# A change to a kernel

A Trainium2 kernel in raw Bass. Each change is traced through the code before it is run; then its result is given, and at the end why.

## The inputs

From the reference program:

~~~python
D_MODEL = 2048
BATCH = 1
SEQ = 256
DEPTH = 2
DEC_BATCH = 8
DEC_SEQ = 1
PAST_LEN = 2048
PAGE_SIZE = 128
HEAD_DIM = 128
N_MIX_HEADS = D_MODEL // HEAD_DIM
N_MEM_HEADS = 4
N_SELF_HEADS = N_MIX_HEADS - N_MEM_HEADS
KV_A = 2
G_A = N_SELF_HEADS // KV_A
KV_B = 4
G_B = N_SELF_HEADS // KV_B
IDX_HEADS = 16
IDX_DIM = 64
TOPK_MAX = 256
N_MEM = 256
N_GROUPS = 4
EXPERTS_PER_GROUP = 4
N_EXPERTS = N_GROUPS * EXPERTS_PER_GROUP
TOP_IN_GROUP = 2
D_EXPERT = D_MODEL // 4
Q_BLOCK = 128
N_A_LAYERS = (DEPTH + 1) // 2
N_B_LAYERS = DEPTH // 2
DN_ALPHA = (2 * DEPTH) ** 0.25
DN_BETA = (8 * DEPTH) ** -0.25
LN_EPS = 1e-5
NEG_INF = -1e30
FORGET_BIAS = 4.0
QS = N_SELF_HEADS * HEAD_DIM
QM = N_MEM_HEADS * HEAD_DIM
KA = KV_A * HEAD_DIM
KB = KV_B * HEAD_DIM
QI = IDX_HEADS * IDX_DIM
SPLIT_A = (QS, QS + KA, QS + 2 * KA, QS + 2 * KA + QI, QS + 2 * KA + QI + IDX_DIM,
           QS + 2 * KA + QI + IDX_DIM + IDX_HEADS)
COLS_A = SPLIT_A[-1] + QM
COLS_B = SPLIT_B[-1] + QM
~~~

The reference program's inputs, by name, type and shape:

~~~text
x_prompt: float32 [1, 256, 2048]
x_sample: float32 [8, 1, 2048]
mem_prompt: float32 [1, 256, 2048]
cache_a_k: float32 [1, 160, 128, 2, 128]
cache_a_v: float32 [1, 160, 128, 2, 128]
cache_a_ik: float32 [1, 160, 128, 64]
cache_b_k: float32 [1, 160, 128, 4, 128]
cache_b_v: float32 [1, 160, 128, 4, 128]
cache_b_lf: float32 [1, 160, 128, 12]
cache_mem_k: float32 [2, 8, 256, 4, 128]
cache_mem_v: float32 [2, 8, 256, 4, 128]
page_table: int32 [8, 16]
w_in_a: float32 [1, 2048, 3664]
w_in_b: float32 [1, 2048, 3084]
b_f: float32 [1, 12]
w_mem_kv: float32 [2, 2048, 1024]
w_o: float32 [2, 2048, 2048]
ln1_g: float32 [2, 2048]
ln1_b: float32 [2, 2048]
ln2_g: float32 [2, 2048]
ln2_b: float32 [2, 2048]
w_r1: float32 [2, 2048, 4]
b_r1: float32 [2, 4]
w_r2: float32 [2, 4, 2048, 4]
b_r2: float32 [2, 4, 4]
w_gate: float32 [2, 16, 2048, 512]
w_up: float32 [2, 16, 2048, 512]
w_down: float32 [2, 16, 512, 2048]
~~~

## The kernel

This version passes the check below. Parts that the changes do not touch are left out, as marked.

~~~python
import concourse.bass as bass
from concourse import mybir
from contextlib import ExitStack
import numpy as np
F32 = mybir.dt.float32
BF16 = mybir.dt.bfloat16
I32 = mybir.dt.int32
ALU = mybir.AluOpType
ACT = mybir.ActivationFunctionType
AX = mybir.AxisListType
P = 128
D = 2048
KC = D // P
SEQ = 256
NB = 8
T = SEQ + NB
# ... lines 17 to 20 left out
H = 12
# ... lines 22 to 32 left out
QUADS = NE // 4
MAX_EXTRA = 2 * T // (CAP + 1)
MAX_QUADS = QUADS + -(-MAX_EXTRA // 4)
# ... lines 36 to 38 left out
N_ITEMS = 9
ROW_BANKS = [4, 5, 6, 0, 1, 2, 3, 4, 5]
# ... lines 41 to 118 left out
        before = self.used[s]
# ... lines 120 to 139 left out
def step_kernel(nc, i, o):
    with ExitStack() as ctx:
        sems = {}
        def S(name):
            if name not in sems:
                sems[name] = ctx.enter_context(nc.semaphore(name))
            return sems[name]
# ... lines 147 to 149 left out
        X = sb("X", KC * T)
        AT = sb("AT", KC * T)
        consts = sb("consts", NC_CONST)
        params = sb("params", 132)
        lnp, rbias, fbias = params[:, 0:128], params[0:20, 128:130], params[0:H, 130:131]
# ... lines 155 to 158 left out
        B = [ctx.enter_context(nc.psum_tensor(f"bank{k}", [P, 512], F32)) for k in range(8)]
        def cst(name, rows=P, lo=0):
            a, n = CONST[name]
            return consts[lo:lo + rows, a:a + n]
        ident = cst("ident")
        def ar(at, n, rows=P):
            return arena[0:rows, at:at + n]
        Xc = [X[:, c * T:(c + 1) * T] for c in range(KC)]
        Ac = [AT[:, c * T:(c + 1) * T] for c in range(KC)]
# ... lines 168 to 172 left out
        for layer in range(2):
# ... lines 174 to 178 left out
            def place(n, rows=P):
                nonlocal at
                at += n
                assert at <= ARENA, at
                return ar(at - n, n, rows)
            a.qT = place(H * T)
            a.IK = ar(0, IK_EARLY * PAGES * 64)
# ... lines 186 to 237 left out
            a.st = place(16)
            a.ov = [a.ovs, a.S[:, 0:512]]
            lay.append(a)
        M = Lay()
        at = 0
        M.xtok = ar(at, 3 * D)
# ... lines 244 to 249 stand in the diff
        M.xsT = AT[:, 0:KC * 2 * P]
        M.ys = ar(at, D)
        M.rest = [ar(at + 512 * k, 512) for k in range(4)]; at += D
        M.sel = ar(at, 3 * P).bitcast(BF16); at += 3 * P
        M.sg = ar(at, 6 * P); at += 6 * P
        M.ex = ar(at, 512); at += 512
        M.hh = ar(at, 512); at += 512
        M.hT = ar(at, 512); at += 512
        M.sq = [ar(at + T * k, T) for k in range(4)]
        M.rstd = ar(at + 4 * T, T)
        M.ind = ar(at, (ENTRIES - NE) * NE * CHUNKS)
        assert (ENTRIES - NE) * NE * CHUNKS <= 3 * T
        M.gt = [ar(at + (3 + k) * T, T) for k in range(2)]; at += 5 * T
        M.sh = ar(at, T); at += T
        M.sqs = ar(at, T); at += T
        M.fix = ar(at, T); at += T
        M.gain = ar(at, 512); at += 512
        M.ab = ar(at, KC); at += KC
        M.lb = ar(at, 4, 20); at += 4
        M.lgT = ar(at, T, 20); at += T
        M.lg = ar(at, 60); at += 60
        M.a4 = [ar(at + 12 * k, 12) for k in range(10)]; at += 120
        M.w16 = [ar(at + 48 * k, 48) for k in range(4)]; at += 192
        M.c1 = [ar(at + 3 * k, 3) for k in range(12)]; at += 36
        M.cnt = ar(at, 16); at += 16
        M.fl = [ar(at + 64 * k, 64) for k in range(4)]; at += 256
        M.LB = ar(at, ENTRIES); at += ENTRIES
        M.LE = ar(at, ENTRIES); at += ENTRIES
        M.d3 = ar(at, 12); at += 12
        M.g3 = ar(at, 12); at += 12
        M.no = ar(at, 8); at += 8
        assert at <= ARENA, at
# ... lines 282 to 287 left out
        for layer in range(2):
# ... lines 289 to 299 left out
        def arrived(eng, layer, name, k=0):
# ... lines 301 to 303 left out
        def leave(mm, layer, name, k=0):
            mm.then_inc(free(layer, units[layer][name, k][0]), 1)
        def left(eng, layer, name, k=0):
# ... lines 307 to 312 left out
        def load_pages(eng, regs, sem, b, first, n, cache, dst):
            w = min(n, 8)
            for g in range(first, first + n, w):
                eng.reg_load(regs[0:w], ptab[0:1, b * PAGES + g:b * PAGES + g + w])
                for k in range(w):
                    page = eng.snap(regs[k], min_val=0, max_val=N_POOL - 1)
                    eng.dma_start(dst(g + k), cache[bass.ds(page, 1)].rearrange("a p w -> (a p) w")).then_inc(sem, 16)
# ... lines 320 to 336 left out
        def _(sp):
            def small_loads():
                sp.dma_start(consts[:, P:], i["consts"][:, P:]).then_inc(S("consts_in"), 16)
# ... lines 340 to 344 left out
                sp.dma_start(fbias[:, :], i["b_f"][0].rearrange("(a b) -> a b", b=1)).then_inc(S("bias_in"), 16)
            pregs = [sp.alloc_register(f"page{k}") for k in range(8)]
            def pages(sem, b, first, n, cache, dst):
                load_pages(sp, pregs, sem, b, first, n, cache, dst)
            def wload(layer, s, w, half, c0, n, at=0, width=None):
# ... lines 350 to 353 left out
                dst = ring[s][:, 0:k * width].rearrange("p (c f) -> p c f", f=width)[:, :, at:at + n]
                sp.dma_start(dst, rows[:, c:c + k, c0:c0 + n]).then_inc(full(layer, s), 16)
            for layer in range(2):
# ... lines 357 to 361 left out
                if layer == 1:
                    sp.wait_ge(S("route_done_l0"), 1)
                    n_quad = sp.value_load(nquad[0:1, 0:1], min_val=QUADS, max_val=MAX_QUADS)
                    waited = set()
                for name, k, n_dma in plan(layer):
                    s, _, _, before = units[layer][name, k]
                    if before:
                        sp.wait_ge(free(layer, s), before)
                    elif layer == 1:
                        n0, _, u0 = moe_at[0]
                        sp.wait_ge(free(0, s), n_quad * 4 + u0[s])
# ... lines 373 to 378 left out
                    elif name == "x":
                        if k == 0:
                            sp.dma_start(consts[:, 0:P], i["consts"][:, 0:P]).then_inc(full(layer, s), 16)
# ... lines 382 to 389 left out
                    elif name == "mem":
                        sp.dma_start(t[:, :].rearrange("p (a d) -> p a d", a=2),
# ... lines 392 to 396 left out
                    elif name in ("qi", "q", "kv", "qm"):
                        c0 = {"qi": QI_AT, "q": 0, "kv": col_kv, "qm": col_qm}[name]
                        wload(layer, s, win, k % 2, c0 + 512 * (k // 2), 512)
                        if (layer, name, k) == (0, "q", 3):
                            sp.dma_start(lay[0].S[NB:P, 0:L1], i["alibi"][NB:P, :]).then_inc(full(layer, s), 16)
# ... lines 402 to 405 left out
                    elif name == "ik":
                        sp.wait_ge(S("table_in"), 16)
# ... lines 408 to 421 left out
                    elif name in ("mk", "mv"):
                        c = i["cache_mem_k" if name == "mk" else "cache_mem_v"][layer]
                        for b in range(4):
                            sp.dma_start(t[:, b * 1024:(b + 1) * 1024].rearrange("p (a w) -> p a w", a=2),
                                         c[4 * k + b].rearrange("(a p) h d -> p a (h d)", p=P))\
                              .then_inc(full(layer, s), 16)
                    elif name == "r":
                        sp.dma_start(t[0:16, 0:512], i["w_r1"][layer].rearrange("(c p) j -> c (p j)", p=P))\
                          .then_inc(full(layer, s), 16)
                        for g in range(4):
                            sp.dma_start(t[16 + 16 * g:32 + 16 * g, 0:512],
                                         i["w_r2"][layer, g].rearrange("(c p) j -> c (p j)", p=P))\
                              .then_inc(full(layer, s), 16)
                sp.wait_ge(S("mixed"), 12 * layer + 1)
                for k, w in enumerate(("ln1_g", "ln1_b")):
                    sp.dma_start(M.gain[k:P:32, :], i[w][layer].rearrange("(q f) -> q f", q=4)).then_inc(S("gain_rows"), 16)
                wg, wu, wd = (i[n][layer] for n in ("w_gate", "w_up", "w_down"))
                def quad_loads(it, experts):
                    for k in range(24):
                        s, _, freed = moe_unit(layer, k, it)
                        sp.wait_ge(free(layer, s), freed - 1)
# ... lines 443 to 450 left out
                        sp.dma_start(ring[s][:, :].rearrange("p (g f) -> p g f", g=1), src).then_inc(full(layer, s), 16)
                with sp.Fori(0, QUADS) as it:
                    quad_loads(it, [it * 4 + k for k in range(4)])
                sp.wait_ge(S(f"route_done_l{layer}"), 1)
                n_all = sp.value_load(nquad[0:1, 0:1], min_val=QUADS, max_val=MAX_QUADS)
                with sp.If(n_all > QUADS):
                    with sp.Fori(QUADS, n_all) as it:
# ... lines 458 to 463 stand in the diff
            for layer in range(2):
                a = lay[layer]
                if layer == 0:
                    pool.memset(a.QIz, 0.0).then_inc(S("zeroed"), 1)
                    pool.wait_ge(S("ix_rows_copied"), 5)
                else:
                    pool.wait_ge(S("ln_out"), 2 * KC)
# ... lines 471 to 476 left out
        def _(pe):
# ... lines 478 to 481 left out
            def release(layer, name, k=0):
                leave(pe.transpose(B[4 - (name == "mem")][0:32, 0:32], ident[0:32, 0:32], ident[0:32, 0:32]), layer, name, k)
            def turn_chunk(t, width, at, bank=0):
# ... lines 485 to 487 left out
                for g in range(2):
                    mm = pe.transpose(B[bank + n % 4][:, g * P:(g + 1) * P], t[:, g * width + at:g * width + at + P], ident)
                mm.then_inc(S("rows_turned"), 1)
            def turn_x():
                for k in range(4):
                    t = arrived(pe, 0, "x", k)
                    if k == 0:
                        bump("rows_turned")
                        for c in range(KC):
                            mm = pe.transpose(B[5][:, c * NB:(c + 1) * NB], t[0:NB, 1024 + c * P:1024 + (c + 1) * P],
                                              ident[0:NB, 0:NB])
# ... lines 499 to 502 left out
            def turn_memory(layer, x):
# ... lines 504 to 506 left out
                if 1 <= x <= 8:
                    t = ring[units[layer]["mem", 0][0]]
                    for c in (2 * x - 2, 2 * x - 1):
                        turn_chunk(t, D, c * P, 4)
            def slab(layer, name, k, src, n_tok, beside=None, ready=None):
# ... lines 512 to 514 left out
                for half in range(2):
                    u = arrived(pe, layer, name, 2 * k + half)
                    for f in range(4):
                        for c in range(8):
                            if ready is not None and f == 0:
                                pe.wait_ge(S("ln_out"), ready + 8 * half + c + 1)
# ... lines 521 to 580 left out
            def indexer(a):
# ... lines 582 to 586 left out
                def turn_keys(x):
# ... lines 588 to 595 left out
                    if x == 8:
                        t = arrived(pe, 0, "ln")
                        pe.transpose(B[1][:, 0:P], t[:, 0:P], ident).then_inc(free(0, units[0]["ln", 0][0]), 1)
# ... lines 599 to 708 left out
            def sample_scores(layer, a):
# ... lines 710 to 788 left out
                pe.transpose(B[6][0:NB, 0:P], a.epn, ident).then_inc(S("s_turned"), 1)
# ... lines 790 to 910 left out
            def squares(layer, cs):
                for c in cs:
                    pe.wait_ge(S("ln_square"), 32 * layer + c + 1)
                    pe.matmul(B[1][:, 0:T], cst("mean"), M.sq[c % 4], start=(c == 0), stop=(c == KC - 1))\
                      .then_inc(S("ln_square_used"), 1)
            def part_sum(bank, c, x):
                g = 32 * (c % 4)
                mm = pe.matmul(bank[g:g + 32, 0:T], cst("mean")[:, 0:32], x, start=(c < 4), stop=(c >= 12))
                if c == KC - 1:
                    mm.then_inc(S("ln_part"), 1)
            def whole_sum(bank, part, n):
                pe.wait_ge(S("ln_part_copied"), n)
                pe.matmul(bank[:, 0:T], cst("row_mean").broadcast_to((P, P)), part, start=True, stop=True)\
                  .then_inc(S("ln_whole"), 1)
            def raw_logits(layer, cs):
                for c in cs:
                    pe.wait_ge(S("ln_scaled"), KC * layer + c + 1)
                    mm = pe.matmul(B[2][:, 0:T], wr[:, 20 * c:20 * c + P], Xc[c], start=(c == 0), stop=(c == KC - 1))
                return mm
            def layer_norm(layer, n_quad):
                for c in range(KC):
                    pe.wait_ge(S(f"scatter_added_l{layer}"), n_quad * 32 + (c + 1))
                    part_sum(B[0], c, Xc[c])
                for c in range(KC):
                    pe.wait_ge(S("ln_square"), 32 * layer + 16 + c + 1)
                    part_sum(B[1], c, Ac[c])
                whole_sum(B[6], M.sh, 3 * layer + 2)
                whole_sum(B[2], M.sqs, 3 * layer + 3)
            def router_sums(layer):
                pe.wait_ge(S("wr_copied"), layer + 1)
                for c in range(KC):
                    g = 16 * layer + c
                    mm = pe.matmul(B[7][0:20, 0:2], wr[:, 20 * c:20 * c + 20], lnp[:, g:g + 33:32],
                                   start=(c == 0), stop=(c == KC - 1))
                mm.then_inc(S("router_sums"), 1)
            def mix(layer):
                for k in range(4):
                    bank0 = 4 * (k % 2)
                    for half in range(2):
# ... lines 950 to 954 left out
                        for f in range(4):
                            for c in range(8):
                                mm = pe.matmul(B[bank0 + f][:, 0:T], u[:, c * 512 + f * P:c * 512 + (f + 1) * P],
                                               Ac[8 * half + c], start=(half == 0 and c == 0),
# ... lines 959 to 962 left out
                        if k == 3 and half == 0:
                            pe.wait_ge(S("rows_summed"), 2 * layer + 1)
                            pe.matmul(B[0][:, 0:T], cst("mean"), M.sh, start=True, stop=True).then_inc(S("ln_mean"), 1)
                pe.wait_ge(S("ln_square_used"), 16 * layer + 12)
                pe.matmul(B[1][:, 0:T], cst("mean"), M.sqs, start=True, stop=False)
                raw_logits(layer, range(6))
                pe.wait_ge(S("rows_summed"), 2 * layer + 2)
                pe.matmul(B[3][:, 0:T], cst("mean"), M.rstd, start=True, stop=True).then_inc(S("ln_shift"), 1)
                squares(layer, range(12, KC))
                raw_logits(layer, range(6, KC)).then_inc(S("raw_logits"), 1)
            def idle_products(n):
                for _ in range(n):
                    pe.matmul(B[0][:, :], cst("ones"), consts[:, 0:512], start=True, stop=True)
            def router_weights(layer):
                u = arrived(pe, layer, "r")
# ... lines 978 to 996 stand in the diff
                pe.wait_ge(S("ln_scaled"), KC * layer + 4 * q + 4)
                if n >= 7:
                    pe.wait_ge(S("rest_made"), N_ITEMS * layer + n - 6)
                for c in range(4):
                    pe.matmul(bank[:, c * P:(c + 1) * P], Xc[4 * q + c][:, t * P:(t + 1) * P], ident,
                              start=(c == 0), stop=False)
            def sample_rows(layer):
                bank = B[ROW_BANKS[8]]
                pe.wait_ge(S("terms_ready"), 2 * layer + 2)
                pe.wait_ge(S("rest_made"), N_ITEMS * layer + 2)
                for c in range(KC):
                    for g in range(4):
                        columns = ident.rearrange("k (p j) -> k p j", j=8)[:, :, 2 * g:2 * g + 2]
                        mm = pe.matmul(bank[32 * g:32 * g + NB, 32 * c:32 * c + 32], M.xs[:, c * NB:(c + 1) * NB], columns,
                                       start=True, stop=True)
                mm.then_inc(S("token_rows"), 1)
            def fix_rows(layer, n):
                q, t, _ = row_item(n)
                bank = B[ROW_BANKS[n]]
                pe.matmul(bank[:, :], M.fix[32 * q:32 * q + 2, t * P:(t + 1) * P], M.gain[32 * q:32 * q + 2, :],
                          start=False, stop=True).then_inc(S("token_rows"), 1)
            def experts(layer):
# ... lines 1019 to 1021 left out
                one = ident[0:20, 0:20]
# ... lines 1023 to 1027 left out
                pe.wait_ge(S("ln_std"), 2 * layer + 1)
                for t in range(2):
                    pe.matmul(B[7][:, 124 + t:125 + t], M.rstd[0:1, t * P:(t + 1) * P], ident[0:1, 0:1], start=True, stop=True)
                for g in range(4):
                    mm = pe.matmul(B[7][32 * g:32 * g + NB, 126:127], M.rstd[0:1, SEQ:T], ident[0:1, 0:1],
                                   start=True, stop=True)
                mm.then_inc(S("router_rows"), 1)
                raw_rows(layer, 1)
                pe.wait_ge(S("terms_ready"), 2 * layer + 1)
                pe.wait_ge(S("gain_rows"), 32 * (layer + 1))
# ... lines 1038 to 1063 left out
                pe.wait_ge(S("rest_made"), N_ITEMS * layer + 4)
                idle_products(4)
                pe.wait_ge(S("low_made"), N_ITEMS * (layer + 1))
# ... lines 1067 to 1138 left out
                def quad(it, final_quad):
# ... lines 1140 to 1149 left out
                    if final_quad:
                        pe.wait_ge(sm("scatter_added"), it * 32 + 32)
                        for c in range(KC):
                            part_sum(B[7], c, Xc[c])
                    gate_up(it, 1, 4, 1)
                    pe.wait_ge(sm("scatter_added"), it * 32 + 32)
                    if final_quad:
                        whole_sum(B[7], M.sh, 3 * layer + 1)
                    if not final_quad:
# ... lines 1159 to 1161 left out
                    if not final_quad:
# ... lines 1163 to 1167 left out
                n_quad = pe.value_load(nquad[0:1, 0:1], min_val=QUADS, max_val=MAX_QUADS)
# ... lines 1169 to 1172 left out
                return n_quad
            turn_x()
            for layer in range(2):
                a = lay[layer]
                if layer == 0:
                    indexer(a)
                    for k in range(1, 3):
                        slab(layer, "q", k, Xc, T)
                else:
                    slab(layer, "q", 0, Xc, T, lambda x: gate_sums(a, x), KC)
                    pe.wait_ge(S("f_step"), 2)
                    slab(layer, "q", 1, Xc, T, lambda x: gate_rows(a, x))
                    pe.wait_ge(S("lf_nat"), 3)
                    pe.wait_ge(S("lf_rows_copied"), 1)
                    slab(layer, "q", 2, Xc, T)
                if layer == 1:
                    slab(layer, "kv", 0, Xc, T)
                slab(layer, "kv", layer, Xc, T, lambda x: turn_memory(layer, x))
                pe.wait_ge(S("rows_copied"), cnt["rows_turned"])
                slab(layer, "qm", 0, Xc, T, lambda x: own_rows(layer, a, x))
                memory(layer, a)
                sample_scores(layer, a)
                attention(layer, a)
# ... lines 1196 to 1203 stand in the diff
            cnt = {}
            def bump(name, k=1):
                cnt[name] = cnt.get(name, 0) + k
                return cnt[name]
            def copy(out, in_, scale=1.0):
                return act.activation(out, in_, ACT.Copy, scale=scale)
            def store(dst, src):
                stores[0] += 1
                act.dma_start(dst, src).then_inc(S("stored"), 16)
            def turn_rows(dst, bank=0):
                for c in range(KC):
                    n = bump("rows")
                    act.wait_ge(S("rows_turned"), n)
                    copy(dst[c][:, 0:SEQ], B[bank + n % 4][:, 0:SEQ]).then_inc(S("rows_copied"), 1)
            def slab(layer, name, k, dsts, n_tok, scale=1.0):
                g = bump("slab")
                left(act, layer, name, 2 * k + 1)
                for f in range(4):
                    c = copy(dsts[f], B[4 * (g % 2) + f][:, 0:n_tok], scale)
                c.then_inc(S("slab_copied"), 1)
            def natural(dsts, w):
                for rows, dst in dsts:
                    n = bump("natural")
                    act.wait_ge(S("natural_ready"), n)
                    copy(dst, B[n % 2][0:rows, 0:w]).then_inc(S("natural_copied"), 1)
            def heads(t, n, w=T):
                return [t[:, k * w:(k + 1) * w] for k in range(n)]
            def indexer(a):
# ... lines 1232 to 1243 left out
                copy(lnp[:, :], B[1][:, 0:P]).then_inc(S("lnp_copied"), 1)
                act.wait_ge(S("kiwi_rows_copied"), 3)
                store(o["a_ik_p"][0, 0].rearrange("(t p) d -> p t d", p=P),
                      a.nat[:, 0:P].rearrange("p (t d) -> p t d", t=2))
                store(o["a_ik_s"][0].rearrange("b a d -> (b a) d"), a.nat[0:NB, P:192])
                def relus(n):
# ... lines 1250 to 1252 left out
                    bank = 4 + 2 * (n % 2) if n < 8 else 2 * (n % 2)
                    for s in range(2):
                        x = act.activation(a.RL[:, 512 * (n % 2) + SEQ * s:512 * (n % 2) + SEQ * (s + 1)],
                                           B[bank + s][:, 0:SEQ], ACT.Relu, scale=64 ** -0.5)
# ... lines 1257 to 1277 left out
                def relu(j):
# ... lines 1279 to 1282 left out
                    act.activation(a.tb[:, 0:w], B[2 if j < 4 else 0][:, 0:w], ACT.Relu,
                                   scale=64 ** -0.5).then_inc(S("ix_relu"), 1)
# ... lines 1285 to 1301 left out
            def forget_gates(a):
# ... lines 1303 to 1308 left out
                act.activation(a.fe, a.fe, ACT.Exp, scale=-1.0).then_inc(S("f_step"), 1)
# ... lines 1310 to 1332 left out
            def sample_scores(layer, a):
                nm, rs = a.st[:, 8:10], a.st[:, 10:12]
                base, n_self = layer * KT_STEPS, NB * a.nk * 4
                for m in range(n_self + 2 * NB):
                    act.wait_ge(S("ks_ready"), base + m + 1)
                    bank = B[(4, 5, 7)[m % 3]] if m < n_self else B[4 + m % 2]
                    copy(a.KTk[m % 6], bank[:, :]).then_inc(S("ks_copied"), 1)
# ... lines 1340 to 1400 left out
            def load_table(f):
                act.activation(M.lb[:, 2:3], cst("mean", 20)[:, 0:1], f)
            def squares(layer, cs):
                for c in cs:
# ... lines 1405 to 1407 left out
                    act.activation(M.sq[c % 4], Xc[c], ACT.Square).then_inc(S("ln_square"), 1)
            def gains(layer, cs):
                for c in cs:
                    if c == 12:
                        act.wait_ge(S("rows_summed"), 2 * layer + 2)
                    act.activation(Xc[c], Xc[c], ACT.Copy, scale=lnp[:, 16 * layer + c:16 * layer + c + 1])\
                       .then_inc(S("ln_scaled"), 1)
            def norm_sums(layer):
                k = 2 * layer
                load_table(ACT.Sqrt)
# ... lines 1418 to 1421 left out
                act.wait_ge(S("ln_var"), k + 1)
                act.activation(M.rstd, M.rstd, ACT.Sqrt, bias=cst("eps")).then_inc(S("ln_std"), 1)
                load_table(ACT.Exp)
            def affine(k):
                layer, j = divmod(k, 2)
                for c in range(KC):
                    act.wait_ge(S("ln_normed"), 16 * k + c + 1)
                    g = 64 * j + 16 * layer + c
                    act.activation(Xc[c], Xc[c], ACT.Identity, bias=lnp[:, g + 32:g + 33], scale=lnp[:, g:g + 1])\
                       .then_inc(S("ln_out"), 1)
            def layer_norm(k, n_quad):
                layer = k // 2
                for c in range(KC):
                    act.wait_ge(S(f"scatter_added_l{layer}"), n_quad * 32 + (c + 1))
                    act.activation(Ac[c], Xc[c], ACT.Square).then_inc(S("ln_square"), 1)
                for part, bank, n in ((M.sh, B[0], 2), (M.sqs, B[1], 3)):
                    act.wait_ge(S("ln_part"), 3 * layer + n)
# ... lines 1439 to 1457 stand in the diff
                scale = M.c1[8][:, t:t + 1] if t < 2 else 1.0
                act.activation(out[0], row_bank(n), ACT.Copy, scale=scale).then_inc(S("high_made"), 1)
            def row_mid(layer, n):
                _, _, out = row_item(n)
                act.wait_ge(S("rest_made"), N_ITEMS * layer + n + 1)
                copy(out[1], row_rest(n)).then_inc(S("mid_made"), 1)
            def experts(layer):
                sm = lambda name: S(f"{name}_l{layer}")
                def router_exp(k):
                    act.wait_ge(S("r_shifted"), 2 * layer + k + 1)
                    shifted = (M.a4[0], M.c1[3])[k]
                    act.activation((M.a4[8], M.c1[9])[k], shifted, ACT.Exp).then_inc(S("r_exp"), 1)
                act.wait_ge(S("row_scale"), layer + 1)
# ... lines 1471 to 1473 left out
                for n in range(2, N_ITEMS + 2):
                    if n < N_ITEMS:
# ... lines 1476 to 1483 left out
                def exp_gate(it, a):
# ... lines 1485 to 1487 left out
                    act.activation(M.ex, B[0][:, :], ACT.Exp, scale=-1.0).then_inc(sm("gate_exp"), 1)
# ... lines 1489 to 1501 left out
                for c in range(KC):
                    act.wait_ge(S("ln_normed"), 32 * layer + c + 1)
                    act.activation(Xc[c], Xc[c], ACT.Identity, bias=M.ab[:, c:c + 1]).then_inc(S("ln_out"), 1)
                act.wait_ge(S(f"route_done_l{layer}"), 1)
                n_quad = act.value_load(nquad[0:1, 0:1], min_val=QUADS, max_val=MAX_QUADS)
                def quad(it, final_quad):
                    exp_gate(it, 0)
                    for a in range(2):
                        act.wait_ge(sm("gt_ready"), it * 2 + a + 1)
                        copy(M.gt[a], B[4 + a][:, 0:T]).then_inc(sm("gt_copied"), 1)
                    hidden_copy(it, 0)
                    rows_out(it, 0)
                    exp_gate(it, 1)
                    if final_quad:
# ... lines 1516 to 1521 stand in the diff
                    rows_out(it, 1)
                last = act.value_load(final[0:1, 0:1], min_val=QUADS - 1, max_val=MAX_QUADS - 1)
                with act.Fori(0, last) as it:
                    quad(it, False)
                quad(last, True)
                return n_quad
# ... lines 1528 to 1538 left out
            turn_rows(Xc)
            for layer in range(2):
# ... lines 1541 to 1556 left out
                turn_rows(Ac, 4)
# ... lines 1558 to 1568 left out
                store(o[pre + "_k_p"][0, 0].rearrange("(t p) k d -> p t (k d)", p=P), KN)
                store(o[pre + "_k_s"][0].rearrange("b a k d -> (b a) (k d)"), a.KNs[:, 0:a.W])
                store(o[pre + "_v_p"][0, 0].rearrange("(t p) k d -> p t (k d)", p=P), VN)
                store(o[pre + "_v_s"][0].rearrange("b a k d -> (b a) (k d)"), a.VNs)
# ... lines 1573 to 1575 left out
                act.wait_ge(S("stored"), 16 * stores[0])
# ... lines 1577 to 1580 left out
                store(o["mem_k_p"][layer, 0].rearrange("(t p) k d -> p t (k d)", p=P), MN)
# ... lines 1582 to 1586 left out
                act.wait_ge(S("stored"), 16 * stores[0])
                store(o["mem_v_p"][layer, 0].rearrange("(t p) k d -> p t (k d)", p=P), MV)
                act.sem_inc(S("memory_done"), 1)
                sample_scores(layer, a)
                attention(layer, a)
                left(act, layer, "r")
                act.wait_ge(S("stored"), 16 * stores[0])
                copy(wr[:, 0:KC * 20].rearrange("p (c a j) -> p c a j", a=5, j=4),
                     B[6][:, 0:320].rearrange("p (j a c) -> p c a j", a=5, c=KC)).then_inc(S("wr_copied"), 1)
# ... lines 1596 to 1602 stand in the diff
            def link(ins):
                chain[0] += 1
                ins.then_inc(S("dve_chain"), 1)
                dve.wait_ge(S("dve_chain"), chain[0])
            def top_k(sc, m8, k):
                for _ in range(k // 8):
                    link(dve.max(m8, sc))
                    link(dve.match_replace(sc, m8, sc, TAKEN))
            def prompt_index(a):
                for n, (t, c) in enumerate(INDEX_STEPS):
# ... lines 1613 to 1640 left out
            def forget_gates(a):
# ... lines 1642 to 1646 left out
                link(dve.tensor_tensor(a.fx, a.fx, a.fe, ALU.subtract))
# ... lines 1648 to 1743 left out
            def mix(layer):
# ... lines 1745 to 1759 left out
                link(dve.tensor_scalar(M.sh, B[0][:, 0:T], KC / 12.0, None, ALU.mult))
                for c in range(12):
                    dve.tensor_tensor(Xc[c], Xc[c], M.sh, ALU.subtract).then_inc(S("ln_centred"), 1)
                for c in range(12, KC):
                    link(dve.scalar_tensor_tensor(Xc[c], Xc[c], ALPHA, M.sh, ALU.mult, ALU.subtract))
                for c in range(12):
                    dve.wait_ge(S("ln_square"), 32 * layer + c + 1)
                    if c == 0:
                        dve.tensor_copy(M.sqs, M.sq[0]).then_inc(S("ln_square_used"), 1)
                    else:
                        dve.tensor_tensor(M.sqs, M.sqs, M.sq[c % 4], ALU.add).then_inc(S("ln_square_used"), 1)
                    dve.wait_ge(S("ln_square_used"), 16 * layer + c + 1)
                left(dve, layer, "o", 7)
                for c in range(12, KC):
                    dve.tensor_tensor(Xc[c], Xc[c], B[c - 8][:, 0:T], ALU.add).then_inc(S("ln_centred"), 1)
                dve.wait_ge(S("ln_centred"), 16 * layer + KC)
                link(dve.tensor_tensor(M.rstd, Xc[12], Xc[13], ALU.add))
                link(dve.tensor_tensor(M.fix, Xc[14], Xc[15], ALU.add))
                dve.tensor_tensor(M.rstd, M.rstd, M.fix, ALU.add).then_inc(S("rows_summed"), 1)
                dve.memset(B[7][:, 64:127], 1.0)
                dve.wait_ge(S("ln_shift"), layer + 1)
                link(dve.tensor_copy(M.sh, B[3][:, 0:T]))
                link(dve.tensor_tensor(M.sqs, M.sh, M.sh, ALU.mult))
                link(dve.tensor_scalar(M.fix, M.sh, cst("row_mean"), None, ALU.mult))
                samples = M.xs.rearrange("p (c b) -> p c b", b=NB)
                shifts = M.xs_shift.rearrange("p (c b) -> p c b", b=NB)
                gain = lnp[:, 16 * layer:16 * layer + KC].unsqueeze(2).broadcast_to((P, KC, NB))
                by_token = lambda x: x.unsqueeze(1).broadcast_to((P, KC, NB))
                link(dve.tensor_tensor(shifts, gain, by_token(M.sh[:, SEQ:T]), ALU.mult))
                dve.wait_ge(S("ln_square_used"), 16 * layer + KC)
                dve.scalar_tensor_tensor(M.rstd, M.sqs, -1.0, B[1][:, 0:T], ALU.mult, ALU.add).then_inc(S("ln_var"), 1)
                dve.wait_ge(S("raw_logits"), layer + 1)
                dve.scalar_tensor_tensor(M.lgT, M.sh[0:20, :], M.lb[:, 0:1], B[2][0:20, 0:T], ALU.mult, ALU.add)\
                   .then_inc(S("logits_copied"), 1)
                dve.wait_ge(S("ln_scaled"), KC * (layer + 1))
                link(dve.tensor_tensor(samples, Xv[:, :, SEQ:T], shifts, ALU.subtract))
                dve.wait_ge(S("ln_std"), k_ln + 1)
                dve.scalar_tensor_tensor(M.fix, M.rstd, cst("row_std"), M.fix, ALU.mult, ALU.add).then_inc(S("terms_ready"), 1)
            def normalise(layer):
                link(dve.reciprocal(M.rstd, M.rstd))
                link(dve.tensor_scalar(M.rstd, M.rstd, ALPHA, None, ALU.mult))
                link(dve.scalar_tensor_tensor(M.sh, M.sh, -1.0, M.rstd, ALU.mult, ALU.mult))
                for q in range(4):
                    x = Xv[:, 4 * q:4 * q + 4, :]
                    link(dve.tensor_tensor(x, x, M.rstd.unsqueeze(1).broadcast_to((P, 4, T)), ALU.mult))
                    for c in range(4 * q, 4 * q + 4):
                        g = lnp[:, 16 * layer + c:16 * layer + c + 1]
                        dve.scalar_tensor_tensor(Xc[c], M.sh, g, Xc[c], ALU.mult, ALU.add).then_inc(S("ln_normed"), 1)
            def layer_norm(k):
                layer = k // 2
                quarter = lambda q: Xv[:, 4 * q:4 * q + 4, :]
                by_chunk = lambda x: x.unsqueeze(1).broadcast_to((P, 4, T))
                def centre(q):
                    link(dve.tensor_tensor(quarter(q), quarter(q), by_chunk(M.fix), ALU.add))
                def scale(q):
                    dve.tensor_tensor(quarter(q), quarter(q), by_chunk(M.rstd), ALU.mult).then_inc(S("ln_normed"), 4)
                dve.wait_ge(S("ln_whole"), 3 * layer + 2)
                link(dve.tensor_copy(M.fix, B[6][:, 0:T]))
                link(dve.tensor_tensor(M.rstd, M.fix, M.fix, ALU.mult))
                dve.wait_ge(S("ln_whole"), 3 * layer + 3)
                dve.scalar_tensor_tensor(M.rstd, B[2][:, 0:T], -1.0, M.rstd, ALU.mult, ALU.subtract)\
                   .then_inc(S("ln_var"), 1)
                centre(0)
                centre(1)
                dve.wait_ge(S("ln_std"), k + 1)
                link(dve.reciprocal(M.rstd, M.rstd))
                scale(0)
                scale(1)
# ... lines 1828 to 1833 stand in the diff
                    dve.wait_ge(S("high_made"), N_ITEMS * layer + n + 1)
                    if t < 2:
                        rest = dve.scalar_tensor_tensor(row_rest(n), row_bank(n), M.c1[8][:, t:t + 1], out[0],
                                                        ALU.mult, ALU.subtract)
                    else:
                        rest = dve.tensor_tensor(row_rest(n), row_bank(n), out[0], ALU.subtract)
                    rest.then_inc(S("rest_made"), 1)
            def lows(layer, items):
                for n in items:
                    _, _, out = row_item(n)
                    dve.wait_ge(S("mid_made"), N_ITEMS * layer + n + 1)
                    dve.tensor_tensor(out[2], row_rest(n), out[1], ALU.subtract).then_inc(S("low_made"), 1)
            def route(layer):
                v3 = lambda x, n: x.rearrange("p (t k) -> p t k", k=n)
                b3 = lambda x, n: x.unsqueeze(2).broadcast_to((P, 3, n))
                dve.wait_ge(S("router_rows"), layer + 1)
                scale = M.c1[8]
                dve.reciprocal(scale, B[7][:, 124:127]).then_inc(S("row_scale"), 1)
                dve.wait_ge(S("row_scale"), layer + 1)
                link(dve.tensor_tensor(v3(M.lg, 20), v3(B[7][:, 64:124], 20), b3(scale, 20), ALU.mult))
# ... lines 1854 to 1857 left out
                mx, v2, f1 = M.c1[0], M.c1[3], M.c1[7]
# ... lines 1859 to 1866 left out
                dve.tensor_tensor(gp, lg[:, :, 0:4], b3(mx, 4), ALU.subtract).then_inc(S("r_shifted"), 1)
# ... lines 1868 to 1874 left out
                link(dve.tensor_tensor(ep, el, b3(mx, 4), ALU.subtract))
# ... lines 1876 to 1889 left out
                link(dve.reciprocal(M.xs_scale, M.rstd[:, SEQ:T]))
                samples = M.xs.rearrange("p (c b) -> p c b", b=NB)
                bias = lnp[:, 32 + 16 * layer:32 + 16 * layer + KC].unsqueeze(2).broadcast_to((P, KC, NB))
                link(dve.tensor_tensor(samples, samples, M.xs_scale.unsqueeze(1).broadcast_to((P, KC, NB)), ALU.mult))
                dve.tensor_tensor(samples, samples, bias, ALU.add).then_inc(S("terms_ready"), 1)
# ... lines 1895 to 1950 left out
            def experts(layer):
# ... lines 1952 to 1963 left out
                def link(ins, done):
                    lk.n += 1
                    ins.then_inc(sm("quad_chain"), 1)
                    dve.wait_ge(sm("quad_chain"), done * lk.per + (lk.base + lk.n))
# ... lines 1968 to 1980 left out
                def scatter_adds(it, a):
                    for c in range(KC):
                        dve.wait_ge(sm("scattered"), it * 32 + (16 * a + c + 1))
                        dve.tensor_tensor(Xc[c], B[2 + c % 4][:, 0:T], Xc[c], ALU.add).then_inc(sm("scatter_added"), 1)
                def hidden(it, a):
                    dve.wait_ge(sm("gate_exp"), it * 2 + a + 1)
                    link(dve.tensor_scalar(M.ex, M.ex, 1.0, None, ALU.add), it)
                    link(dve.reciprocal(M.ex, M.ex), it)
# ... lines 1989 to 2000 left out
                for n in range(2, N_ITEMS):
                    lows(layer, [n])
                    if n + 2 < N_ITEMS:
# ... lines 2004 to 2008 left out
                n_quad = dve.value_load(nquad[0:1, 0:1], min_val=QUADS, max_val=MAX_QUADS)
                normalise(layer)
                dve.wait_ge(S("ln_out"), 32 * layer + KC)
                dve.sem_inc(sm("scatter_added"), 16)
                lk.base, lk.n = lk.n, 0
                def quad(it, final_quad):
                    hidden(it, 0)
                    if not final_quad:
# ... lines 2017 to 2020 left out
                    if final_quad:
                        dve.wait_ge(S("ln_whole"), 3 * layer + 1)
                        for c in range(KC):
                            shifted = dve.tensor_tensor(Xc[c], Xc[c], B[7][:, 0:T], ALU.add)
# ... lines 2025 to 2031 left out
                assert lk.n == LINKS_PER_QUAD, lk.n
                lk.n = 0
                quad(last, True)
                dve.wait_ge(sm("scatter_added"), n_quad * 32 + 16)
            dve.wait_ge(S("consts_in"), 16)
            for layer in range(2):
# ... lines 2038 to 2042 left out
                    sample_topk(a)
                    prompt_topk(a)
                    add_mask(a)
                else:
                    forget_gates(a)
                    cached_gates(a)
                sample_softmax(layer, a)
# ... lines 2050 to 2059 stand in the diff
        'ln1_g', 'ln1_b', 'ln2_g', 'ln2_b', 'w_r1', 'b_r1', 'w_r2', 'b_r2', 'w_gate', 'w_up', 'w_down']
_OUTS = [("y_prompt", (1, SEQ, D)), ("y_sample", (NB, 1, D)),
         ("a_k_p", (1, 1, SEQ, 2, P)), ("a_v_p", (1, 1, SEQ, 2, P)), ("a_ik_p", (1, 1, SEQ, 64)),
         ("b_k_p", (1, 1, SEQ, 4, P)), ("b_v_p", (1, 1, SEQ, 4, P)), ("b_lf_p", (1, 1, SEQ, H)),
         ("mem_k_p", (2, 1, 256, HM, P)), ("mem_v_p", (2, 1, 256, HM, P)),
         ("a_k_s", (1, NB, 1, 2, P)), ("a_v_s", (1, NB, 1, 2, P)), ("a_ik_s", (1, NB, 1, 64)),
         ("b_k_s", (1, NB, 1, 4, P)), ("b_v_s", (1, NB, 1, 4, P)), ("b_lf_s", (1, NB, 1, H))]
# ... lines 2067 to 2083 left out
~~~

## The check

Each version is built for the chip and then run in the instruction-level simulator with its race detector on. The run must end, and the outputs must be finite and agree with the reference within bounds. A version can fail by a data race, a semaphore race, a deadlock, NaN or inf, wrong values, a read of memory that it has not written, or a refusal by the build. The simulator fills memory that was never written with NaN and refuses most reads of bytes that still belong to an earlier tile.

## Change 1, to the kernel above

~~~diff
--- before.py
+++ after.py
@@ -244,6 +244,8 @@
         parts = ar(at, 27 * D // 8).bitcast(BF16); at += 27 * D // 8
         M.part = [[parts[:, (3 * t + k) * D:(3 * t + k + 1) * D] for k in range(3)] for t in range(2)]
         M.part.append([parts[:, 6 * D + k * D // 4:6 * D + (k + 1) * D // 4] for k in range(3)])
+        M.rows = [ar(D * t, D) for t in range(2)] + [ar(2 * D, 512)]
+        M.dg = [ar(2 * D + 512 + P * c, P) for c in range(KC)]
         M.xs = ar(at, KC * NB); at += KC * NB
         M.xs_shift = ar(at, KC * NB); at += KC * NB
         M.xs_scale = ar(at, NB); at += NB
@@ -458,6 +460,13 @@
                         sp.reg_load(pregs[0:4], ent[0:1, bass.ds(it * 4, 4)])
                         experts = [sp.snap(g, min_val=0, max_val=NE - 1) for g in pregs[0:4]]
                         quad_loads(it, experts)
+            sp.wait_ge(S("low_made"), 2 * N_ITEMS)
+            for k, w in enumerate(("ln2_g", "ln2_b")):
+                sp.dma_start(M.gain[k:P:32, :], i[w][1].rearrange("(q f) -> q f", q=4)).then_inc(S("gain_rows"), 16)
+            sp.wait_ge(S("token_rows_copied"), 2)
+            for q in range(4):
+                sp.dma_start(o["y_sample"].rearrange("b a d -> (b a) d")[:, 512 * q:512 * q + 512],
+                             M.rows[2][32 * q:32 * q + NB, :]).then_inc(S("stored"), 16)
             sp.wait_ge(S("stored"), 16 * N_STORES)
         @block.gpsimd
         def _(pool):
@@ -978,19 +987,53 @@
                 for j in range(4):
                     mm = pe.transpose(B[6][:, j * 80:(j + 1) * 80], u[0:80, j:j + 4 * (P - 1) + 1:4], ident[0:80, 0:80])
                 leave(mm, layer, "r")
-            def last_rows():
-                for t in range(3):
-                    rows = P if t < 2 else NB
+            def last_raw(bank, q, t):
+                for c in range(4):
+                    pe.matmul(bank[:, c * P:(c + 1) * P], Xc[4 * q + c][:, t * P:(t + 1) * P], M.dg[4 * q + c],
+                              start=(c == 0), stop=False)
+            def last_fix(bank, q, t):
+                pe.matmul(bank[:, :], M.fix[32 * q:32 * q + 2, t * P:(t + 1) * P], M.gain[32 * q:32 * q + 2, :],
+                          start=False, stop=True).then_inc(S("last_rows"), 1)
+            def last_norm(n_quad):
+                for c in range(KC):
+                    pe.wait_ge(S("scatter_added_l1"), n_quad * 32 + (c + 1))
+                    part_sum(B[0], c, Xc[c])
+                for c in range(KC):
+                    pe.wait_ge(S("ln_square"), 32 + 16 + c + 1)
+                    part_sum(B[1], c, Ac[c])
+                whole_sum(B[6], M.sh, 5)
+                pe.wait_ge(S("ln_scaled"), 3 * KC)
+                last_raw(B[2], 0, 0)
+                whole_sum(B[7], M.sqs, 6)
+                for q in range(1, 4):
+                    last_raw(B[2 + q], q, 0)
+                for c in range(4):
                     for q in range(4):
-                        n = 4 * t + q + 1
-                        if n > 4:
-                            pe.wait_ge(S("token_rows_copied"), n - 4)
-                        if t == 0:
-                            pe.wait_ge(S("ln_out"), 3 * KC + 4 * q + 4)
-                        for c in range(4):
-                            mm = pe.transpose(B[2 + n % 4][0:rows, c * P:(c + 1) * P],
-                                              Xc[4 * q + c][:, t * P:t * P + rows], ident)
-                        mm.then_inc(S("last_rows"), 1)
+                        pe.matmul(B[0][32 * q:32 * q + NB, c * P:(c + 1) * P], Xc[4 * q + c][:, SEQ:T], M.dg[4 * q + c],
+                                  start=(c == 0), stop=False)
+                last_raw(B[1], 0, 1)
+                pe.wait_ge(S("ln_std"), 4)
+                for t in range(2):
+                    pe.matmul(B[7][:, 300 + t:301 + t], M.rstd[0:1, t * P:(t + 1) * P], ident[0:1, 0:1], start=True, stop=True)
+                for g in range(4):
+                    mm = pe.matmul(B[7][32 * g:32 * g + NB, 302:303], M.rstd[0:1, SEQ:T], ident[0:1, 0:1],
+                                   start=True, stop=True)
+                mm.then_inc(S("router_rows"), 1)
+                pe.wait_ge(S("terms_ready"), 5)
+                pe.wait_ge(S("gain_rows"), 96)
+                for q in range(4):
+                    last_fix(B[2 + q], q, 0)
+                for q in range(4):
+                    mm = pe.matmul(B[0][32 * q:32 * q + NB, :], M.fix[32 * q:32 * q + 2, SEQ:T], M.gain[32 * q:32 * q + 2, :],
+                                   start=False, stop=True)
+                mm.then_inc(S("last_rows"), 1)
+                last_raw(B[6], 1, 1)
+                last_fix(B[1], 0, 1)
+                last_fix(B[6], 1, 1)
+                for q in (2, 3):
+                    pe.wait_ge(S("ln_normed"), 48 + q - 1)
+                    last_raw(B[2 * q - 2], q, 1)
+                    last_fix(B[2 * q - 2], q, 1)
             def raw_rows(layer, n):
                 q, t, _ = row_item(n)
                 bank = B[ROW_BANKS[n]]
@@ -1196,8 +1239,9 @@
                 router_weights(layer)
                 mix(layer)
                 n_quad = experts(layer)
-                layer_norm(layer, n_quad)
-            last_rows()
+                if layer == 0:
+                    layer_norm(layer, n_quad)
+            last_norm(n_quad)
         stores = [0]
         @block.scalar
         def _(act):
@@ -1439,19 +1483,25 @@
                     copy(part, bank[:, 0:T]).then_inc(S("ln_part_copied"), 1)
                 act.wait_ge(S("ln_var"), k + 1)
                 act.activation(M.rstd, M.rstd, ACT.Sqrt, bias=cst("eps")).then_inc(S("ln_std"), 1)
-                load_table(ACT.Exp)
-                affine(k)
-            def token_rows():
-                for t in range(3):
-                    rows = P if t < 2 else NB
-                    for q in range(4):
-                        n = 4 * t + q + 1
-                        act.wait_ge(S("last_rows"), n)
-                        copy(M.xtok[0:rows, t * D + 512 * q:t * D + 512 * (q + 1)], B[2 + n % 4][0:rows, :])\
-                            .then_inc(S("token_rows_copied"), 1)
-                    act.wait_ge(S("token_rows_copied"), 4 * t + 4)
-                    dst = o["y_prompt"][0, t * P:(t + 1) * P, :] if t < 2 else o["y_sample"].rearrange("b a d -> (b a) d")
-                    store(dst, M.xtok[0:rows, t * D:(t + 1) * D])
+                if layer == 0:
+                    load_table(ACT.Exp)
+                    affine(k)
+            def last_rows():
+                def row(q, t, n, bank):
+                    act.wait_ge(S("last_rows"), n)
+                    out = M.rows[t][:, 512 * q:512 * (q + 1)]
+                    act.activation(out, bank[:, :], ACT.Copy, scale=M.c1[8][:, t:t + 1]).then_inc(S("token_rows_copied"), 1)
+                act.wait_ge(S("row_scale"), 3)
+                row(1, 0, 2, B[3])
+                row(0, 2, 5, B[0])
+                row(0, 1, 6, B[1])
+                act.wait_ge(S("token_rows_copied"), 3)
+                act.wait_ge(S("ln_normed"), 48 + 3)
+                store(o["y_prompt"][0, 0:P, :], M.rows[0])
+                row(2, 1, 8, B[2])
+                act.wait_ge(S("token_rows_copied"), 4)
+                act.wait_ge(S("ln_normed"), 48 + 5)
+                store(o["y_prompt"][0, P:SEQ, :], M.rows[1])
             def row_high(layer, n):
                 _, t, out = row_item(n)
                 act.wait_ge(S("token_rows"), N_ITEMS * layer + n + 1)
@@ -1516,6 +1566,9 @@
                         load_table(ACT.Sqrt)
                         act.wait_ge(S("ln_part"), 3 * layer + 1)
                         copy(M.sh, B[7][:, 0:T]).then_inc(S("ln_part_copied"), 1)
+                    if final_quad and layer == 1:
+                        for c in range(KC):
+                            copy(M.dg[c], ident, lnp[:, 80 + c:81 + c]).then_inc(S("ln_scaled"), 1)
                     if not final_quad:
                         gather_copies(it + 1)
                     hidden_copy(it, 1)
@@ -1596,7 +1649,7 @@
                 norm_sums(layer)
                 n_quad = experts(layer)
                 layer_norm(2 * layer + 1, n_quad)
-            token_rows()
+            last_rows()
         @block.vector
         def _(dve):
             chain = [0]
@@ -1828,6 +1881,25 @@
                 for q in (2, 3):
                     centre(q)
                     scale(q)
+            def last_norm():
+                dve.memset(B[7][:, 300:303], 1.0)
+                dve.wait_ge(S("ln_whole"), 5)
+                link(dve.tensor_copy(M.fix, B[6][:, 0:T]))
+                link(dve.tensor_tensor(M.rstd, M.fix, M.fix, ALU.mult))
+                dve.wait_ge(S("ln_whole"), 6)
+                dve.scalar_tensor_tensor(M.rstd, B[7][:, 0:T], -1.0, M.rstd, ALU.mult, ALU.subtract)\
+                   .then_inc(S("ln_var"), 1)
+                link(dve.tensor_scalar(M.fix, M.fix, cst("row_mean"), -1.0, ALU.mult, ALU.mult))
+                dve.wait_ge(S("ln_std"), 4)
+                dve.scalar_tensor_tensor(M.fix, M.rstd, cst("row_std"), M.fix, ALU.mult, ALU.add).then_inc(S("terms_ready"), 1)
+                scale = M.c1[8]
+                dve.wait_ge(S("router_rows"), 3)
+                dve.reciprocal(scale, B[7][:, 300:303]).then_inc(S("row_scale"), 1)
+                dve.wait_ge(S("row_scale"), 3)
+                for q, t, n, bank in ((0, 0, 1, B[2]), (2, 0, 3, B[4]), (3, 0, 4, B[5]), (1, 1, 7, B[6]), (3, 1, 9, B[4])):
+                    dve.wait_ge(S("last_rows"), n)
+                    dve.tensor_scalar(M.rows[t][:, 512 * q:512 * (q + 1)], bank[:, :], scale[:, t:t + 1], None, ALU.mult)\
+                       .then_inc(S("ln_normed"), 1)
             def rests(layer, items):
                 for n in items:
                     _, t, out = row_item(n)
@@ -2050,10 +2122,12 @@
                 prompt_attention(layer, a)
                 mix(layer)
                 experts(layer)
-                layer_norm(2 * layer + 1)
-        assert stores[0] == N_STORES, stores[0]
+                if layer == 0:
+                    layer_norm(1)
+            last_norm()
+        assert stores[0] + 4 == N_STORES, stores[0]
 QI_AT = H * P + 2 * 256
-N_STORES = 2 + 4 + 2 + 2 + 4 + 2 + 3
+N_STORES = 2 + 4 + 2 + 2 + 4 + 2 + 2 + 4
 LINKS_PER_QUAD = 12
 _INS = ['x_prompt', 'x_sample', 'mem_prompt', 'cache_a_k', 'cache_a_v', 'cache_a_ik', 'cache_b_k', 'cache_b_v',
         'cache_b_lf', 'cache_mem_k', 'cache_mem_v', 'page_table', 'w_in_a', 'w_in_b', 'b_f', 'w_mem_kv', 'w_o',
~~~

### Trace

**Step 1, the hunks.**
- Layout: `M.rows` at arena 0..4608 and `M.dg` at 4608..6656, over `parts` (0..6912).
- SP: reloads `M.gain` with ln2, then sends four `y_sample` stores.
- PE: `last_rows` becomes `last_raw`, `last_fix` and `last_norm`, on banks 0 to 7.
- PE tail: `layer_norm` runs only for layer 0.
- ACT: affine only for layer 0; new `last_rows`; `M.dg` copies in the final quad of layer 1, incrementing `ln_scaled`.
- DVE: `last_norm`, with a memset in B[7], the statistics, the scale and five row copies.
- `N_STORES` 19 to 22, and the assert.

**Step 2, layout.** Does `M.dg` fit inside `parts`? Its end is 4608 + 16*128 = 6656, below 27*2048/8 = 6912. `M.rows[2]` ends at 4608, where `M.dg[0]` begins. `at` does not grow.
Are `parts` dead when ACT writes `M.dg`? The write sits in `quad(last, True)`. Gathers for quad it+1 are evacuated by ACT under `if not final_quad: gather_copies(it + 1)`, so ACT has consumed the last gather an iteration earlier. The waits inside `gather_copies` are left out. The high, mid and low writers finish before any gather.

**Step 3, `M.dg` values.** `copy(M.dg[c], ident, lnp[:, 80 + c:81 + c])` is a diagonal of column 80+c. The affine used 64*j+16*layer+c, which for j=1, layer=1 is 80+c, the ln2 gain. `ln_scaled` has 16 per layer from `gains`, then 16 more: 48 = `3 * KC`. The order holds.

**Step 4, SP gain load.** `low_made` reaches 18 only after every row item of layer 1 has passed `token_rows`, hence after the last `fix_rows` read of `M.gain`. `gain_rows` gets 2*16 per load, three loads, 96. PE waits for the full total, so no partial DMA count can satisfy it.

**Step 5, PE statistics.** `scatter_added_l1` ends at 16 + 32*n_quad, which equals the wait at c=15. `ln_square` ends at 64 = 32+16+16. `ln_part_copied` 5 and 6, and `ln_whole` 5 and 6, follow value 4 of the final quad. B[2] is overwritten by `last_raw` after all scatter adds have read it; B[3..5] likewise. B[0] and B[1] are reused after `ln_part_copied` 6, which follows both ACT copies.

**Step 6, the memset.** `dve.memset(B[7][:, 300:303], 1.0)` comes after DVE's wait on scatter_added. PE's `whole_sum(B[7], M.sqs, 6)` writes columns 0..263 of the same bank. Does anything put the memset first? PE waits on ACT's `ln_part_copied`, and ACT waits on PE's `ln_part`; neither passes through DVE after the last scatter add. No semaphore orders the two. The Trainium skill's PSUM page calls simultaneous access by two engines to one bank and quadrant a collision, even on disjoint columns.
In time: the memset has three columns per partition and is DVE's next instruction after that wait. PE must first finish the c=15 sum into B[0], sixteen sums into B[1] that each need an ACT square, the B[6] sum, the first raw item and another ACT copy. An overlap is very unlikely, and no byte is shared. The hazard stays open only for a detector that demands a semaphore edge per bank.
The later accesses close: PE writes columns 300..302 after `ln_std` 4, which needs `ln_var`, issued by DVE behind the memset and after reading B[7]. `start=True` clears bits, not data, so the ones survive on unwritten partitions.

**Step 7, algebra.** `centre` adds B[6], so B[6] is -mean and `row_mean` carries -1 at rows 32q. `M.fix * row_mean * -1` is then -mean at those rows, matching mix, where +mean times `row_mean` is used. Adding `rstd * row_std` after the square root puts std in the bias row. The result (x*g - mean*g + std*b)/std is the layer norm. The variance line keeps the old form, with B[7] replacing B[2].

**Step 8, accumulation.** `last_raw` starts at c=0, clearing the bank's bits, so chunks 1 to 3 overwrite clear columns; `last_fix` adds. In B[0], each q has its own quadrant and its own start at c=0. The sample fixes use row tiles 32q into quadrant q of one bank. Two row tiles in one bank carry a warning from AWS, yet the measured collision in the skill's PSUM page is for one bank and one quadrant; here the quadrants differ. Each `last_fix` otherwise goes to its own bank or follows its raw product in PE order.

**Step 9, counts and banks of the rows.** `last_rows`: B2,B3,B4,B5 give 1 to 4, samples 5, B1 6, B6 7, B2 8, B4 9. ACT takes (2,B3), (5,B0), (6,B1), (8,B2); DVE takes (1,B2), (3,B4), (4,B5), (7,B6), (9,B4). All agree. PE reuses B[2] after `ln_normed` 49, the DVE read of B2, and B[4] after 50, the read of B4. B[6] is reused after `terms_ready` 5, past DVE's linked copy.
`ln_normed` before this is 16+16+16 = 48. `terms_ready` is 4+1, `ln_std` 4, `router_rows` 3, `row_scale` 3. No wait runs in a circle: DVE's items 1, 3, 4 precede PE's reuse, and ACT's do not depend on item 8 early.

**Step 10, unwritten reads.** ACT copies all of B[0], including partitions 32q+8 onward. Columns 264..511 there hold gate results, since `exp_gate` reads `B[0][:, :]`. They are finite, and the scale there is 1/1. Only 32q..32q+7 leave.

**Step 11, stores.** `M.rows[0]` needs one ACT copy and DVE's three: token_rows_copied 3, ln_normed 51. `M.rows[1]` needs 4 and 53. SP's value 2 is the sample copy. Total: 18 on ACT plus 4 on SP is 22, matching the assert. ACT's earlier `stored` waits come before the SP stores can start, so those cannot be met by them.

**Step 12, removals.** The dropped affine's last 16 `ln_out` increments were awaited by the removed transposes alone among printed lines; DVE's 48 comes from `experts`. The removed Exp table load has no Exp after it.

**Step 13, weighing.** Values, counts and legality agree. The riskiest access is the B[7] memset, unordered by semaphore against `whole_sum(B[7], ...)`, though disjoint in bytes and far apart in time. The riskiest new write that is fully ordered is `M.dg` over `parts`, closed by the gather copies preceding the final quad. The forecast is a pass, with a bank race as the main alternative.

Verdict before the run: it passes the check (chance of passing: 62 in 100).

### Result

The version failed with a data race.

~~~text
PsumBankConflict: PSUM bank conflict (core 0): PE WRITE(bank7) and the earlier DVE WRITE(bank7) both use PSUM bank 7, partitions 0-31, and nothing orders them: the earlier instruction is DVE instruction #1166 and engine PE is only synchronized with DVE instructions through #1165.
Prior Instruction I-18840 : DVE Memset wait:S[scatter_added_l1]>=R[DVE_tmp_18837] out=[dt.float32@bank7_set+300:[[512, 128], [1, 3]]] mode=Const constant=1065353216 
Current Instruction I-12609 :  PE Matmult wait:S[ln_part_copied]>=6 out=[dt.float32@bank7_set:[[512, 128], [1, 264]]] in=[dt.float32@arena_set+13496:[[17160, 128], [1, 264]], dt.float32@consts_set+2068:[[2254, 128], [0, 128]]] start_tensor_calc=True stop_tensor_calc=True tile_size=(128, 128) tile_position=(0, 0)  update:S[ln_whole]++1
~~~

## Trying a fix

Step 6 found this fault: DVE instruction #1166 is the memset of `B[7]` columns 300 to 302, and PE, at `ln_part_copied` 6, knows DVE only through #1165. A repair can order the two bank 7 writes; DVE's existing wait for `ln_whole` 6 can do it.

~~~diff
--- before.py
+++ after.py
@@ -1883,9 +1883,9 @@
                     scale(q)
             def last_norm():
-                dve.memset(B[7][:, 300:303], 1.0)
                 dve.wait_ge(S("ln_whole"), 5)
                 link(dve.tensor_copy(M.fix, B[6][:, 0:T]))
                 link(dve.tensor_tensor(M.rstd, M.fix, M.fix, ALU.mult))
                 dve.wait_ge(S("ln_whole"), 6)
+                dve.memset(B[7][:, 300:303], 1.0)
                 dve.scalar_tensor_tensor(M.rstd, B[7][:, 0:T], -1.0, M.rstd, ALU.mult, ALU.subtract)\
                    .then_inc(S("ln_var"), 1)
~~~

The memset now follows the matmul that raises `ln_whole` to 6 and precedes the DVE instruction that raises `ln_var`. PE's next bank 7 writes follow `ln_std` 4, so both sides are ordered, and the ones still stand on unwritten partitions. No count changes. The remaining risk is a fault hidden behind this one, mainly the sample products in `B[0]` or the reuse of `parts`; that is smaller than the case for a pass. Chance of passing: 82 in 100.

The patched version passed the check.

The run confirms that bank 7 is now ordered on both sides and that nothing behind this fault fails the check; the patched version was not run on a chip. The patch cures the fault with an order that was already waited for. It gives up only the memset's freedom to run before the second whole sum. The sample products in `B[0]` and the reuse of `parts`, named as risks, passed unchanged.

## Why change 1 failed

The rule goes by bank and partition quadrant, in the check and on the Trainium skill's PSUM page: two engines need an order even where their columns are disjoint. Before the change the last layer norm put its whole sums in banks 6 and 2, and DVE had no memset there, so no such pair arose.

By the PSUM page a real overlap raises `PSUM_COLLISION` and mostly drops the engine's write, so unwritten partitions could lose their ones. Whether a chip would overlap was not run; the memset is tiny, and after the last scatter add PE still has twenty-two products to issue, with ACT's squares and copies to wait for, so overlap looks unlikely.

The trace in hindsight. Step 6 found the exact pair and wrote "No semaphore orders the two", then let it go on timing: "An overlap is very unlikely, and no byte is shared". Neither answers the check, which fails a bank conflict that nothing orders. Its sentence that the hazard "stays open only for a detector" is also false: the collision on the PSUM page, which step 6 itself cites, is one of the chip. The printed waits settled it: the memset has no `then_inc`, and PE's next wait that depends on anything DVE does after it is `ln_std` 4, reached only after the matmul. Step 13 then ranked a certain lack of order as a mere alternative.

Step 2 rests the death of `parts` on `gather_copies`, whose waits are not printed; the patched version passed with that unchanged.

To carry over. When a change adds a read or a write of a PSUM bank that another engine also uses, look, by bank and quadrant, for an order through semaphores in one direction or the other, direct or through other instructions; disjoint columns and a long gap in time are not an order.
